# A change to a kernel

A Trainium2 kernel in Tile for eight cores. Each change is traced through the code before it is run; then its result is given, and at the end why.

## The inputs

From the reference program:

~~~python
D_MODEL = 1024
BATCH = 1
SEQ = 512
DEPTH = 1
HEAD_DIM = 64
N_HEADS = D_MODEL // HEAD_DIM
ML_HEADS = N_HEADS // 4
FOX_HEADS = (N_HEADS - ML_HEADS) // 2
MOBA_HEADS = N_HEADS - ML_HEADS - FOX_HEADS
FOX_W = FOX_HEADS * HEAD_DIM
ML_W = ML_HEADS * HEAD_DIM
MOBA_W = MOBA_HEADS * HEAD_DIM
Q_BLOCK = 128
ML_CHUNK = 64
ML_CONV = 4
MOBA_BLOCK = 256
MOBA_TOPK = 3
ALIBI_MAX = 8.0
D_FF = ((8 * D_MODEL // 3 + 255) // 256) * 256
EPS = 1e-6
SPLIT_SIZES = (FOX_W, FOX_W, FOX_W, FOX_HEADS,
               ML_W, ML_W, ML_W, ML_HEADS, ML_HEADS, ML_W,
               MOBA_W, MOBA_W, MOBA_W)
IN_COLS = sum(SPLIT_SIZES)
kernel_name = 'hybrid_fox_mlstm_moba_block'
_drawn_inputs = setup_float32
def setup_float32(seed: int = 0) -> dict:
    key = jax.random.key(0)
    ks = jax.random.split(key, 22)
    n = jax.random.normal
    f32 = jnp.float32
    return {
        'x': n(ks[0], (BATCH, SEQ, D_MODEL), f32),
        'c': n(ks[1], (BATCH, D_MODEL), f32),
        'w_ada': n(ks[2], (DEPTH, D_MODEL, 6 * D_MODEL), f32) * (0.5 * D_MODEL ** -0.5),
        'b_ada': n(ks[3], (DEPTH, 6 * D_MODEL), f32) * 0.01,
        'norm1_g': 1.0 + 0.02 * n(ks[4], (DEPTH, D_MODEL), f32),
        'norm2_g': 1.0 + 0.02 * n(ks[5], (DEPTH, D_MODEL), f32),
        'w_in': n(ks[6], (DEPTH, D_MODEL, IN_COLS), f32) * D_MODEL ** -0.5,
        'fox_f_bias': 2.0 + 0.1 * n(ks[7], (DEPTH, FOX_HEADS), f32),
        'fox_q_g': 1.0 + 0.02 * n(ks[8], (DEPTH, HEAD_DIM), f32),
        'fox_k_g': 1.0 + 0.02 * n(ks[9], (DEPTH, HEAD_DIM), f32),
        'ml_conv_w': n(ks[10], (DEPTH, ML_CONV, 2 * ML_W), f32) * ML_CONV ** -0.5,
        'ml_conv_b': 0.01 * n(ks[11], (DEPTH, 2 * ML_W), f32),
        'ml_i_bias': 0.1 * n(ks[12], (DEPTH, ML_HEADS), f32),
        'ml_f_bias': 3.0 + 0.1 * n(ks[13], (DEPTH, ML_HEADS), f32),
        'ml_h_g': 1.0 + 0.02 * n(ks[14], (DEPTH, ML_W), f32),
        'moba_q_g': 1.0 + 0.02 * n(ks[15], (DEPTH, HEAD_DIM), f32),
        'moba_k_g': 1.0 + 0.02 * n(ks[16], (DEPTH, HEAD_DIM), f32),
        'w_out': n(ks[17], (DEPTH, D_MODEL, D_MODEL), f32) * D_MODEL ** -0.5,
        'w_gate_up': n(ks[18], (DEPTH, D_MODEL, 2 * D_FF), f32) * D_MODEL ** -0.5,
        'w_down': n(ks[19], (DEPTH, D_FF, D_MODEL), f32) * D_FF ** -0.5,
    }
def setup_float32(seed=0):
    import zlib
    import numpy as np
    out = dict(_drawn_inputs(seed))
    spreads = {}
    factors = {'b_ada': 5.728,
     'norm1_g': 8.0,
     'norm2_g': 8.0,
     'fox_f_bias': 8.0,
     'fox_q_g': 8.0,
     'fox_k_g': 8.0,
     'ml_conv_b': 64.0,
     'ml_i_bias': 64.0,
     'ml_f_bias': 8.0,
     'ml_h_g': 51.671,
     'moba_q_g': 8.0,
     'moba_k_g': 8.0}
    for name, (base, spread) in spreads.items():
        noise = np.random.default_rng([zlib.crc32(name.encode()), seed]).standard_normal(out[name].shape)
        drawn = base * np.exp(spread * noise) if base else spread * noise
        out[name] = __import__('jax').numpy.asarray(drawn.astype(out[name].dtype))
    for name, factor in factors.items():
        out[name] = (out[name] * factor).astype(out[name].dtype)
    return out
def setup_inputs():
    return {k: jnp.asarray(v).astype(jnp.bfloat16) for k, v in setup_float32(0).items()}
~~~

## The kernel

This version passes the check below.

~~~python
import numpy as np
import ml_dtypes
from concourse import mybir
import concourse.bass as bass
BF = mybir.dt.bfloat16
F = mybir.dt.float32
H = mybir.dt.float16
A = mybir.AluOpType
ACT = mybir.ActivationFunctionType
X = mybir.AxisListType.X
EN = mybir.EngineType
G = [list(range(8))]
CORES = ("core_a", "core_b", "hbm")
EPS = 1e-6
NEG = -1e30
def input_shard_spec():
    return {
        "w_ada": (None, CORES, None),
        "c": (None, CORES),
        "x": (None, CORES, None),
    }
def _const_tables():
    i = np.arange(128)
    ident = np.eye(128)
    mask_nat = np.where(i[None, :] > i[:, None], NEG, 0.0)
    bf = np.concatenate([ident, mask_nat, mask_nat.T], 1).astype(ml_dtypes.bfloat16)
    pair = ((i[:, None] % 64) == (i[None, :] % 64)).astype(np.float32)
    tri = (i[:, None] <= i[None, :]).astype(np.float32)
    mask_t = np.where(i[:, None] > i[None, :], -NEG, 0.0)
    f = np.concatenate([np.eye(128), tri, mask_t], 1).astype(np.float32)
    slopes = 2.0 ** (-8.0 * np.arange(1, 7) / 6.0)
    core = np.zeros((8, 128, 10), np.float32)
    for p in range(8):
        if p < 3:
            core[p, :, 0] = 1.0
            core[p, :, 1] = -1.0 / 16
        elif p < 6:
            for tb in range(4):
                for h in range(2):
                    core[p, :, 2 + tb * 2 + h] = slopes[2 * (p - 3) + h] * (tb * 128 + i) / 16
    return bf, pair, f, core
def kernel(tc, ins, outs):
    nc = tc.nc
    out = outs[0]
    pe, ve, ac, po, sp = nc.tensor, nc.vector, nc.scalar, nc.gpsimd, nc.sync
    bf_np, pair_np, f_np, core_np = _const_tables()
    bf_t = nc.inline_tensor(bf_np)
    pair_t = nc.inline_tensor(pair_np)
    f_t = nc.inline_tensor(f_np)
    core_t = nc.inline_tensor(core_np)
    pid = nc.partition_id()
    sync_dep = mybir.DependencyInfo(mybir.DependencyClass.Sync, mybir.DependencyReason.DATA)
    def gate(d, on):
        tc.add_manual_dep(d.ins, on.ins.name, sync_dep, reason="load held behind an exchange")
    def exchange(*sends):
        with tc.collective(replica_groups=G, shared_outs=[o for _, o, _ in sends], sems=len(sends)) as cc:
            incs = []
            for sem, (kind, o, i) in zip(cc.sems, sends):
                pat = {"repeat": "R p f -> S p R f"} if kind == "gather" else {"rearrange": "R p S f -> S p R f"}
                incs.append(cc.remote_dma_broadcast_einops(o, i, remote_sem=sem, **pat))
            for sem, inc, (_, o, _) in zip(cc.sems, incs, sends):
                cc.wait_inc(sem, inc, acquire=[o])
    with tc.sbuf_pool(name="sb", bufs=1) as sb, tc.psum_pool(name="ps", bufs=1) as pp, \
            tc.manual_schedule(engines={EN.PE, EN.DVE, EN.Activation, EN.Pool, EN.SP}):
        def bank(i, shape, dt, name):
            return pp.tile(shape, dt, tag=f"b{i}", name=name)
        def T(shape, dt, name):
            return sb.tile(shape, dt, name=name)
        wada = T([128, 6144], BF, "wada")
        wa = ins["w_ada"][0]
        ccol = T([128, 1], BF, "ccol")
        xo = T([128, 512], BF, "xo")
        pair_f = T([128, 128], F, "pair_f")
        cb = T([128, 384], BF, "cb")
        rows = T([64, 128], BF, "rows")
        sp.dma_start(out=xo[0:64, :], in_=ins["x"][0][:, 0:512])
        ac.dma_start(out=xo[64:128, :], in_=ins["x"][0][:, 512:1024])
        po.dma_start(out=pair_f[:], in_=pair_t[:, :])
        ac.preload_act_table_set("natural_log_exp_and_others")
        sp.dma_start(out=ccol[:], in_=ins["c"].rearrange("o k -> k o"))
        po.dma_start(out=cb[:], in_=bf_t[:, :])
        sp.dma_start(out=wada[:, 0:2048], in_=wa[:, 0:2048])
        po.dma_start(out=rows[0:48, :], in_=ins["b_ada"][0].rearrange("(j p) -> j p", p=128))
        po.dma_start(out=rows[48:56, :], in_=ins["norm1_g"][0].rearrange("(j p) -> j p", p=128))
        po.dma_start(out=rows[56:64, :], in_=ins["norm2_g"][0].rearrange("(j p) -> j p", p=128))
        w_in = ins["w_in"][0].rearrange("(c p) n -> p c n", p=128)
        p3 = pid // 3
        p6 = pid // 6
        pm3 = pid % 3
        wq = T([128, 8, 512], BF, "wq")
        wg = T([128, 8, 6], BF, "wg")
        g_off = nc.s_assert_within(pm3 * 2 + p6 * 774 + 1152, 0, 3336)
        sp.dma_start(out=wg[:], in_=w_in[:, :, bass.ds(g_off, 6)])
        q_off = nc.s_assert_within(pid * 128 + p3 * 1806 - p6 * 3222, 0, 3342 - 128)
        sp.dma_start(out=wq[:, :, 0:128], in_=w_in[:, :, bass.ds(q_off, 128)])
        pm2 = pid % 2
        ct = T([128, 10], F, "ct")
        sp.dma_start(out=ct[:], in_=core_t[bass.ds(pid, 1), :, :].rearrange("a p f -> p (a f)"))
        gb = T([128, 6], BF, "gb")
        sp.dma_start(out=gb[:, 0:2], in_=ins["fox_f_bias"][0:1, bass.ds(pm3 * 2, 2)].to_broadcast([128, 2]))
        sp.dma_start(out=gb[:, 2:4], in_=ins["ml_f_bias"][0:1, bass.ds(pm2 * 2, 2)].to_broadcast([128, 2]))
        sp.dma_start(out=gb[:, 4:6], in_=ins["ml_i_bias"][0:1, bass.ds(pm2 * 2, 2)].to_broadcast([128, 2]))
        k_off = nc.s_assert_within(pid * 128 + p3 * 1806 - p6 * 3350 + 384, 0, 3342 - 128)
        v_off = nc.s_assert_within(pid * 128 + p3 * 1806 - p6 * 3478 + 768, 0, 3342 - 128)
        o_off = nc.s_assert_within(pm2 * 128 + 1934, 0, 3342 - 128)
        ident = cb[:, 0:128]
        mask_nat = cb[:, 128:256]
        mask_kq = cb[:, 256:384]
        epsc = T([128, 1], F, "epsc")
        ve.memset(epsc[:], EPS)
        wrm = T([128, 512], BF, "wrm")
        ve.memset(wrm[:], 0.0)
        ones_f = T([128, 128], F, "ones_f")
        ve.memset(ones_f[:], 1.0)
        zf = T([128, 1], F, "zf")
        ve.memset(zf[:], 0.0)
        def warm(n, bk, name):
            wb = bank(bk, [128, 512], F, name)
            for _ in range(n):
                pe.matmul(wb[:], wrm[:, 0:128], wrm[:], start=True, stop=True)
        junk = T([128, 512], BF, "junk")
        ss = T([128, 1], F, "ss")
        ac.activation(out=junk[:], in_=xo[:], func=ACT.Square, accum_out=ss[:])
        small = bank(7, [128, 512], F, "small0")
        pe.matmul(small[:, 0:1], pair_f[:], ss[:], start=True, stop=True)
        sce = T([128, 1], F, "sce")
        ac.activation(out=sce[:], in_=ccol[:], func=ACT.Exp, scale=-1.0)
        rr = T([128, 1], F, "rr")
        ac.activation(out=rr[:], in_=small[:, 0:1], func=ACT.Ln, scale=1.0 / 1024, bias=epsc[:])
        ac.activation(out=rr[:], in_=rr[:], func=ACT.Exp, scale=-0.5)
        sc1p = T([128, 1], F, "sc1p")
        ve.tensor_scalar(out=sc1p[:], in0=sce[:], scalar1=1.0, scalar2=None, op0=A.add)
        scr = T([128, 1], F, "scr")
        ve.reciprocal(out=scr[:], in_=sc1p[:])
        sct = T([128, 1], BF, "sct")
        ve.tensor_tensor(out=sct[:], in0=ccol[:], in1=scr[:], op=A.mult)
        ident_h = T([128, 128], H, "ident_h")
        ve.tensor_copy(out=ident_h[:], in_=ident)
        xn = T([128, 512], H, "xn")
        ve.tensor_scalar(out=xn[:], in0=xo[:], scalar1=rr[:], scalar2=None, op0=A.mult)
        xT = bank(1, [128, 4, 128], H, "xT")
        for j in range(4):
            pe.transpose(xT[:, j, :], xn[:, j * 128:(j + 1) * 128], ident_h[:])
        ms1 = T([128, 16], F, "ms1")
        for j in range(16):
            pe.matmul(small[:, 16 + j:17 + j], wada[:, j * 128:(j + 1) * 128], sct[:], start=True, stop=True)
        xs = T([128, 4, 128], H, "xs")
        ve.tensor_copy(out=xs[:, 0:2, :], in_=xT[:, 0:2, :])
        ve.tensor_copy(out=ms1[:], in_=small[:, 16:32])
        last_xs = ve.tensor_copy(out=xs[:, 2:4, :], in_=xT[:, 2:4, :])
        vps = bank(2, [128, 64], BF, "vps")
        pe.transpose(vps[:], rows[:], ident[0:64, 0:64])
        vecs = T([128, 64], F, "vecs")
        ve.tensor_copy(out=vecs[:], in_=vps[:])
        warm(8, 0, "wrm0")
        mg1 = T([128, 8, 16], F, "mg1")
        xg = T([128, 2, 8, 256], H, "xg")
        exchange(("gather", mg1[:], ms1[:]), *(("gather", xg[:, a], xs[:, 2 * a:2 * a + 2, :].rearrange("p j t -> p (j t)")) for a in range(2)))
        gate(sp.dma_start(out=wq[:, :, 128:256], in_=w_in[:, :, bass.ds(k_off, 128)]), last_xs)
        cf = T([128, 384], F, "cf")
        sp.dma_start(out=cf[:], in_=f_t[:, :])
        sp.dma_start(out=wq[:, :, 256:384], in_=w_in[:, :, bass.ds(v_off, 128)])
        gains = T([64, 4], BF, "gains")
        for n, nm in enumerate(("fox_q_g", "fox_k_g", "moba_q_g", "moba_k_g")):
            sp.dma_start(out=gains[:, n:n + 1], in_=ins[nm].rearrange("o k -> k o"))
        cvw = T([128, 2, 4], BF, "cvw")
        cvb = T([128, 2], BF, "cvb")
        for t in range(2):
            sp.dma_start(out=cvw[:, t, :], in_=ins["ml_conv_w"][0].rearrange("j c -> c j")[bass.ds(pm2 * 128 + t * 256, 128), :])
            sp.dma_start(out=cvb[:, t:t + 1], in_=ins["ml_conv_b"].rearrange("o k -> k o")[bass.ds(pm2 * 128 + t * 256, 128), :])
        sp.dma_start(out=wq[:, :, 384:512], in_=w_in[:, :, bass.ds(o_off, 128)])
        hg = T([128, 128], BF, "hg")
        sp.dma_start(out=hg[:], in_=ins["ml_h_g"][0:1, bass.ds(pm2 * 128, 128)].to_broadcast([128, 128]))
        sp.dma_start(out=wada[:, 2048:4096], in_=wa[:, 2048:4096])
        sp.dma_start(out=wada[:, 4096:6144], in_=wa[:, 4096:6144])
        wo = T([128, 8, 1024], BF, "wo")
        w_out = ins["w_out"][0]
        chunk_row = [0, 128, 256, 640, 768, 896, 384, 512]
        for ch in range(8):
            sp.dma_start(out=wo[:, ch, :], in_=w_out[chunk_row[ch]:chunk_row[ch] + 128, :])
        KA = ((0, 4, 1, 5), (2, 6, 3, 7))
        KO = KA[0] + KA[1]
        wgu = T([128, 8, 2, 352], BF, "wgu")
        wgu_d = ins["w_gate_up"][0].rearrange("(c p) (t n) -> c p t n", p=128, t=2)
        gu_off = nc.s_assert_within(pid * 352, 0, 2816 - 352)
        def load_gu(n):
            return sp.dma_start(out=wgu[:, KO[n]], in_=wgu_d[KO[n]][:, :, bass.ds(gu_off, 352)])
        for n in range(4):
            load_gu(n)
        wd = T([128, 3, 8, 1024], BF, "wd")
        w_down = ins["w_down"][0].rearrange("(r q) n -> q r n", r=8)
        MT = ((0, 128), (128, 128), (256, 96))
        wd_list = [(j, r) for j in range(3) for r in range(8)]
        def load_wd(n):
            j, r = wd_list[n]
            q0, qn = MT[j]
            return sp.dma_start(out=wd[0:qn, j, r, :], in_=w_down[q0:q0 + qn, r, :])
        ident_f = cf[:, 0:128]
        tri_f = cf[:, 128:256]
        mask_t = cf[:, 256:384]
        qk = T([128, 4, 2, 2, 67], H, "qk")
        rawp = T([128, 2, 515], BF, "rawp")
        vaug = T([128, 4, 2, 66], BF, "vaug")
        kg = T([128, 1], F, "kg")
        mr1 = T([128, 16], F, "mr1")
        mod1 = T([128, 16], F, "mod1")
        a1 = T([128, 8], F, "a1")
        hnT = T([128, 8, 512], H, "hnT")
        NWARM = (5, 5)
        ve.memset(qk[:, :, 0, :, 64:65], 0.0)
        ve.memset(qk[:, :, 0, :, 65:67], 1.0)
        ve.memset(qk[:, :, 1, :, 64:65], 1.0)
        ve.memset(rawp[:, :, 0:3], 0.0)
        ve.memset(vaug[:, :, :, 64:65], 1.0)
        ve.memset(kg[:], 1.0)
        def front(arm):
            warm(NWARM[arm], 0, f"wrmb{arm}")
            ve.tensor_reduce(out=mr1[:], in_=mg1[:].rearrange("p r f -> p f r"), op=A.add, axis=X)
            ve.tensor_tensor(out=mod1[:], in0=mr1[:], in1=vecs[:, 0:16], op=A.add)
            ve.scalar_tensor_tensor(out=a1[:], in0=mod1[:, 8:16], scalar=1.0, in1=vecs[:, 48:56], op0=A.add, op1=A.mult)
            for a in range(2):
                for n, ch in enumerate(KA[a]):
                    o_ = hnT[:, ch, :].rearrange("p (r t) -> p r t", r=8)
                    i_ = xg[:, a, :, n * 64:(n + 1) * 64]
                    if n < 3:
                        ve.tensor_scalar(out=o_, in0=i_, scalar1=a1[:, ch:ch + 1], scalar2=mod1[:, ch:ch + 1], op0=A.mult, op1=A.add)
                    else:
                        ac.activation(out=o_, in_=i_, func=ACT.Identity, scale=a1[:, ch:ch + 1], bias=mod1[:, ch:ch + 1])
        yT = T([128, 512], BF, "yT")
        yn = T([128, 4, 128], BF, "yn")
        ms2 = T([128, 32], F, "ms2")
        def gates(small):
            for tb in range(4):
                for n, kk in enumerate(KO):
                    pe.matmul(small[:, tb * 6:tb * 6 + 6], hnT[:, kk, tb * 128:(tb + 1) * 128], wg[:, kk, :], start=(n == 0), stop=(n == 7))
            return small[:, 0:24].rearrange("p (a b) -> p a b", a=4)
        def mod2_partial(small):
            for j in range(32):
                pe.matmul(small[:, 64 + j:65 + j], wada[:, (16 + j) * 128:(17 + j) * 128], sct[:], start=True, stop=True)
        class LogSig:
            def __init__(self, T, fx, pre):
                self.mn = T([128, 4, 2], F, pre + "mn")
                ve.tensor_scalar(out=self.mn[:], in0=fx[:], scalar1=0.0, scalar2=None, op0=A.min)
                na = T([128, 4, 2], F, pre + "na")
                ve.scalar_tensor_tensor(out=na[:], in0=self.mn[:], scalar=2.0, in1=fx[:], op0=A.mult, op1=A.subtract)
                ex = T([128, 4, 2], F, pre + "ex")
                ac.activation(out=ex[:], in_=na[:], func=ACT.Exp)
                self.l1 = T([128, 4, 2], F, pre + "l1")
                ac.activation(out=self.l1[:], in_=ex[:], func=ACT.Ln, bias=1.0)
                self.lf = T([128, 4, 2], F, pre + "lf")
                self.pf = T([128, 3, 2], F, pre + "pf")
            def prefix(self):
                lf, pf = self.lf, self.pf
                ve.tensor_tensor(out=lf[:], in0=self.mn[:], in1=self.l1[:], op=A.subtract)
                ve.tensor_copy(out=pf[:, 0, :], in_=lf[:, 0, :])
                ve.tensor_tensor(out=pf[:, 1, :], in0=lf[:, 0, :], in1=lf[:, 1, :], op=A.add)
                ve.tensor_tensor(out=pf[:, 2, :], in0=pf[:, 1, :], in1=lf[:, 2, :], op=A.add)
            def cumsum(self, small):
                cum = small[:, 32:40].rearrange("p (a b) -> p a b", a=4)
                pe.matmul(cum, tri_f, self.lf[:], start=True, stop=False)
                pe.matmul(cum[:, 1:4, :], ones_f[:], self.pf[:], start=False, stop=True)
                return cum
        with tc.If(pid > 5, preferred_fallthrough_block=True), tc.sbuf_pool(name="sm", bufs=1, reuse_waits="tile") as sa:
            def TA(shape, dt, name):
                return sa.tile(shape, dt, name=name)
            front(1)
            small = bank(7, [128, 512], F, "small2")
            fg = gates(small)
            fx = TA([128, 4, 2], F, "mfx")
            ve.tensor_tensor(out=fx[:], in0=fg[:, :, 4:6], in1=gb[:, 2:4].unsqueeze(1).to_broadcast([128, 4, 2]), op=A.add)
            ls = LogSig(TA, fx, "m")
            ac.preload_act_table_set("exp_and_others")
            ix = TA([128, 4, 2], F, "mix")
            ve.tensor_tensor(out=ix[:], in0=fg[:, :, 0:2], in1=gb[:, 4:6].unsqueeze(1).to_broadcast([128, 4, 2]), op=A.add)
            ls.prefix()
            def raw_proj(t):
                raw = bank(t, [128, 512], F, f"raw{t}")
                for n, kk in enumerate(KO):
                    pe.matmul(raw[:], wq[:, kk, t * 128:(t + 1) * 128], hnT[:, kk, :], start=(n == 0), stop=(n == 7))
                if t == 0:
                    ve.tensor_copy(out=rawp[:, t, 3:515], in_=raw[:])
                else:
                    ac.copy(out=rawp[:, t, 3:515], in_=raw[:])
            raw_proj(0)
            cum = ls.cumsum(small)
            Fc = TA([128, 4, 2], F, "Fc")
            ve.tensor_copy(out=Fc[:], in_=cum)
            u = TA([128, 4, 2], F, "u")
            ve.tensor_tensor(out=u[:], in0=ix[:], in1=Fc[:], op=A.subtract)
            u16 = TA([128, 2, 2, 4], H, "u16")
            u16f = TA([128, 2, 4], F, "u16f")
            ve.tensor_scalar(out=u16f[:], in0=u[:].rearrange("p t h -> p h t"), scalar1=1.0 / 16, scalar2=None, op0=A.mult)
            ve.tensor_copy(out=u16[:, 0], in_=u16f[:])
            ve.tensor_tensor(out=u16[:, 1], in0=u16f[:], in1=u16[:, 0], op=A.subtract)
            ident16 = TA([128, 128], H, "ident16")
            ve.tensor_scalar(out=ident16[:], in0=ident, scalar1=16.0, scalar2=None, op0=A.mult)
            cvwf = TA([128, 10], F, "cvwf")
            ve.tensor_copy(out=cvwf[:, 0:8], in_=cvw[:].rearrange("p t j -> p (t j)"))
            ve.tensor_copy(out=cvwf[:, 8:10], in_=cvb[:])
            cdg = TA([128, 10, 128], BF, "cdg")
            one_b = TA([128, 1], BF, "one_b")
            ve.memset(one_b[:], 1.0)
            cln = TA([128, 2], F, "cln")
            ve.memset(cln[:, 0:1], float(np.log(EPS)))
            ve.memset(cln[:, 1:2], 1e-36)
            for j in range(10):
                ve.tensor_scalar(out=cdg[:, j, :], in0=ident, scalar1=cvwf[:, j:j + 1], scalar2=None, op0=A.mult)
            raw_proj(1)
            Mb = [TA([128, 512], F, f"Mb{h}") for h in range(2)]
            Md = [TA([128, 4, 128], F, f"Md{h}") for h in range(2)]
            Um = [TA([128, 4, 128], F, f"Um{h}") for h in range(2)]
            for h in range(2):
                po.tensor_tensor(out=Um[h][:], in0=mask_t.unsqueeze(1).to_broadcast([128, 4, 128]), in1=u[:, :, h:h + 1].to_broadcast([128, 4, 128]), op=A.subtract)
            def running_max(h):
                ub = bank(5 + h, [128, 512], F, f"ub{h}")
                for tb in range(4):
                    for part in range(2):
                        pe.matmul(ub[:, tb * 128:(tb + 1) * 128], u16[:, part, h, tb:tb + 1].to_broadcast([128, 128]), ident16[:], start=(part == 0), stop=(part == 1))
                ve.tensor_tensor_scan(out=Mb[h][:], data0=ub[:], data1=zf[:].to_broadcast([128, 512]), initial=0.0, op0=A.max, op1=A.max)
                po.tensor_tensor(out=Md[h][:], in0=Mb[h][:].rearrange("p (a b) -> p a b", a=4), in1=Um[h][:], op=A.add)
            cvs = []
            cth = []
            qkb = []
            def conv(t):
                cv = bank(2 + t, [128, 512], F, f"cv{t}")
                for j in range(4):
                    pe.matmul(cv[:], cdg[:, t * 4 + j, :], rawp[:, t, j:j + 512], start=(j == 0), stop=False)
                pe.matmul(cv[:], cdg[:, 8 + t, :], one_b[:].to_broadcast([128, 512]), start=False, stop=True)
                cvs.append(cv)
            def conv_tanh(t):
                th_ = TA([128, 512], F, f"cth{t}")
                ac.activation(out=th_[:], in_=cvs[t][:], func=ACT.Tanh, scale=0.5)
                cth.append(th_)
            def conv_silu(t):
                qb_ = TA([128, 512], BF, f"mq{t}")
                ve.scalar_tensor_tensor(out=qb_[:], in0=cth[t][:], scalar=1.0, in1=cvs[t][:], op0=A.add, op1=A.mult)
                qkb.append(qb_)
            D = [TA([128, 4, 512], H, f"D{h}") for h in range(2)]
            Dd = [TA([128, 4, 128], H, f"Dd{h}") for h in range(2)]
            PT = [TA([128, 4, 512], BF, f"mPT{h}") for h in range(2)]
            th = TA([128, 4, 128], F, "th")
            go = TA([128, 4, 128], H, "go")
            hgo = TA([128, 4, 2, 64], F, "hgo")
            hsq = TA([128, 4, 2, 65], F, "hsq")
            hss = TA([128, 4, 2], F, "hss")
            zz = TA([128, 4, 2], F, "zz")
            rz = TA([128, 4, 2], F, "rz")
            def vo(tb):
                ps = bank((4, 0, 6, 4)[tb], [128, 256], F, f"vo{tb}")
                for n, kk in enumerate(KO):
                    pe.matmul(ps[:], hnT[:, kk, tb * 128:(tb + 1) * 128], wq[:, kk, 256:512], start=(n == 0), stop=(n == 7))
                return ps
            def vo_out(tb, ps):
                ac.copy(out=vaug[:, tb, :, 0:64], in_=ps[:, 0:128].rearrange("p (h d) -> p h d", h=2))
                ac.activation(out=th[:, tb, :], in_=ps[:, 128:256], func=ACT.Tanh, scale=0.5)
            def decay_off(h):
                for sbk in range(3):
                    ac.activation(out=D[h][:, sbk, (sbk + 1) * 128:512], in_=Mb[h][:, (sbk + 1) * 128:512], func=ACT.Exp, scale=-1.0, bias=u[:, sbk, h:h + 1])
            def decay_diag(h):
                ac.activation(out=Dd[h][:], in_=Md[h][:], func=ACT.Exp, scale=-1.0)
            def scores(h, sbk, bk):
                s = bank(bk, [128, 512], F, f"ms{sbk}{h}")
                pe.matmul(s[:, sbk * 128:512], qkb[1][h * 64:(h + 1) * 64, sbk * 128:(sbk + 1) * 128], qkb[0][h * 64:(h + 1) * 64, sbk * 128:512], start=True, stop=True)
                if sbk < 3:
                    ve.scalar_tensor_tensor(out=PT[h][:, sbk, (sbk + 1) * 128:512], in0=s[:, (sbk + 1) * 128:512], scalar=0.125 / 4, in1=D[h][:, sbk, (sbk + 1) * 128:512], op0=A.mult, op1=A.mult)
                ve.scalar_tensor_tensor(out=PT[h][:, sbk, sbk * 128:(sbk + 1) * 128], in0=s[:, sbk * 128:(sbk + 1) * 128], scalar=0.125 / 4, in1=Dd[h][:, sbk, :], op0=A.mult, op1=A.mult)
            running_max(0)
            running_max(1)
            conv(0)
            conv(1)
            conv_tanh(0)
            conv_silu(0)
            decay_off(0)
            conv_tanh(1)
            conv_silu(1)
            decay_diag(0)
            v0 = vo(0)
            for sbk in range(4):
                scores(0, sbk, (1, 2, 3, 5)[sbk])
            v1 = vo(1)
            decay_off(1)
            decay_diag(1)
            mncol = small[:, 48:56].rearrange("p (h t) -> p t h", h=2)
            for h in range(2):
                for tb in range(4):
                    pe.matmul(small[:, 48 + h * 4 + tb:49 + h * 4 + tb], Mb[h][0:1, tb * 128:(tb + 1) * 128], ident_f[0:1, 0:1], start=True, stop=True)
            v2 = vo(2)
            for sbk in range(4):
                scores(1, sbk, (1, 2, 3, 5)[sbk])
            vo_out(0, v0)
            v3 = vo(3)
            for tb, ps in ((1, v1), (2, v2), (3, v3)):
                vo_out(tb, ps)
            ac.preload_act_table_set("natural_log_exp_and_others")
            hps = [bank((0, 1)[h], [128, 4, 66], F, f"mhps{h}") for h in range(2)]
            def weigh(h):
                for jb in range(4):
                    for sbk in range(jb + 1):
                        pe.matmul(hps[h][:, jb, 0:65], PT[h][:, sbk, jb * 128:(jb + 1) * 128], vaug[:, sbk, h, 0:65], start=(sbk == 0), stop=(sbk == jb))
                ac.activation(out=hsq[:, :, h, :], in_=hps[h][:, :, 0:65], func=ACT.Square)
            weigh(0)
            weigh(1)
            mod2_partial(small)
            ms_ = TA([128, 4, 2], F, "msum")
            ve.tensor_tensor(out=ms_[:], in0=mncol, in1=Fc[:], op=A.add)
            em2 = TA([128, 4, 2], F, "em2")
            ac.activation(out=em2[:], in_=ms_[:], func=ACT.Exp, scale=-2.0, bias=cln[:, 0:1])
            ve.scalar_tensor_tensor(out=go[:], in0=th[:], scalar=1.0, in1=hg[:].unsqueeze(1).to_broadcast([128, 4, 128]), op0=A.add, op1=A.mult)
            for h in range(2):
                ve.tensor_reduce(out=hss[:, :, h], in_=hsq[:, :, h, 0:64], op=A.add, axis=X)
            ve.scalar_tensor_tensor(out=zz[:], in0=hsq[:, :, :, 64], scalar=EPS, in1=em2[:], op0=A.mult, op1=A.max)
            ve.scalar_tensor_tensor(out=zz[:], in0=hss[:], scalar=1.0 / 64, in1=zz[:], op0=A.mult, op1=A.add)
            ac.activation(out=rz[:], in_=zz[:], func=ACT.Ln, bias=cln[:, 1:2])
            ac.activation(out=rz[:], in_=rz[:], func=ACT.Exp, scale=-0.5)
            for h in range(2):
                ve.scalar_tensor_tensor(out=hgo[:, :, h, :], in0=hps[h][:, :, 0:64], scalar=0.5, in1=go[:, :, h * 64:(h + 1) * 64], op0=A.mult, op1=A.mult)
            for a in range(2):
                aa = slice(2 * a, 2 * a + 2)
                ve.tensor_tensor(out=yn[:, aa].rearrange("p t (h d) -> p t h d", h=2), in0=hgo[:, aa], in1=rz[:, aa].unsqueeze(3).to_broadcast([128, 2, 2, 64]), op=A.mult)
            ac.copy(out=ms2[:], in_=small[:, 64:96])
        with tc.If(pid < 6, preferred_fallthrough_block=True), tc.sbuf_pool(name="sa", bufs=1, reuse_waits="tile") as sa:
            def TA(shape, dt, name):
                return sa.tile(shape, dt, name=name)
            front(0)
            small = bank(7, [128, 512], F, "small1")
            fg = gates(small)
            fx = TA([128, 4, 2], F, "fx")
            ve.tensor_tensor(out=fx[:], in0=fg[:, :, 0:2], in1=gb[:, 0:2].unsqueeze(1).to_broadcast([128, 4, 2]), op=A.add)
            ls = LogSig(TA, fx, "s")
            gp = TA([64, 2], F, "gp")
            ve.tensor_tensor(out=gp[:, 0:1], in0=gains[:, 0:1], in1=gains[:, 1:2], op=A.mult)
            ve.tensor_tensor(out=gp[:, 1:2], in0=gains[:, 2:3], in1=gains[:, 3:4], op=A.mult)
            gd = TA([64, 1], F, "gd")
            ve.tensor_tensor(out=gd[:], in0=gp[:, 0:1], in1=gp[:, 1:2], op=A.subtract)
            gs = TA([64, 1], F, "gs")
            ve.scalar_tensor_tensor(out=gs[:], in0=gd[:], scalar=ct[0:64, 0:1], in1=gp[:, 1:2], op0=A.mult, op1=A.add)
            ve.tensor_scalar(out=kg[0:64, :], in0=gs[:], scalar1=0.125 / 16, scalar2=None, op0=A.mult)
            sq = TA([128, 4, 256], F, "sq")
            ssq = TA([128, 4, 4], F, "ssq")
            lq = TA([128, 4, 4], F, "lq")
            rq = TA([128, 4, 4], F, "rq")
            qkT = [bank(2 + h, [128, 2, 512], H, f"qkT{h}") for h in range(2)]
            qks_all = TA([128, 2, 2, 512], H, "qks")
            qks = [qks_all[:, h] for h in range(2)]
            ips = {}
            ips = {}
            def in_proj(tb):
                ps = ips[tb] = bank((0, 1, 4, 5)[tb], [128, 256], F, f"ips{tb}")
                for n, kk in enumerate(KO):
                    pe.matmul(ps[:], hnT[:, kk, tb * 128:(tb + 1) * 128], wq[:, kk, 0:256], start=(n == 0), stop=(n == 7))
            def stats(tb):
                ps = ips[tb]
                ac.activation(out=sq[:, tb, :], in_=ps[:, 0:256], func=ACT.Square)
                ve.tensor_reduce(out=ssq[:, tb, :], in_=sq[:, tb, :].rearrange("p (g d) -> p g d", g=4), op=A.add, axis=X)
                ac.activation(out=lq[:, tb, :], in_=ssq[:, tb, :], func=ACT.Ln, scale=1.0 / 64, bias=epsc[:])
                ac.activation(out=rq[:, tb, :], in_=lq[:, tb, :], func=ACT.Exp, scale=-0.5)
            vps_ = []
            def v_proj(tb):
                if not vps_:
                    vps_.append(bank(6, [128, 4, 128], F, "vproj"))
                for n, kk in enumerate(KO):
                    pe.matmul(vps_[0][:, tb, :], hnT[:, kk, tb * 128:(tb + 1) * 128], wq[:, kk, 256:384], start=(n == 0), stop=(n == 7))
            def scale_qk(tb):
                ve.tensor_tensor(out=qk[:, tb].rearrange("p t h d -> p (t h) d")[:, :, 0:64], in0=ips[tb][:, 0:256].rearrange("p (g d) -> p g d", g=4), in1=rq[:, tb, :].unsqueeze(2).to_broadcast([128, 4, 64]), op=A.mult)
            def trans(tb):
                for h in range(2):
                    for t in range(2):
                        pe.transpose(qkT[h][0:67, t, tb * 128:(tb + 1) * 128], qk[:, tb, t, h, :], ident_h[:])
            def evac(a):
                for h in range(2):
                    ac.copy(out=qks[h][0:67, 0, a * 256:(a + 1) * 256], in_=qkT[h][0:67, 0, a * 256:(a + 1) * 256])
                    ve.tensor_scalar(out=qks[h][0:67, 1, a * 256:(a + 1) * 256], in0=qkT[h][0:67, 1, a * 256:(a + 1) * 256], scalar1=kg[0:67, :], scalar2=None, op0=A.mult)
            nmq = TA([128, 4, 2], H, "nmq")
            sbank = {}
            def row_mm(qb, h, bk):
                N = (qb + 1) * 128
                s = sbank[qb, h] = bank(bk, [128, 512], F, f"s{qb}{h}")
                pe.matmul(s[:, 0:N], qks[h][0:67, 0, qb * 128:(qb + 1) * 128], qks[h][0:67, 1, 0:N], start=True, stop=False)
                pe.matmul(s[:, N - 128:N], ident, mask_nat, start=False, stop=True)
            def row_red(qb, h):
                ve.tensor_reduce(out=nmq[:, qb, h:h + 1], in_=sbank[qb, h][:, 0:(qb + 1) * 128], op=A.max, axis=X, negate=True)
            def max_t(a, hs, bk, name):
                mrow = bank(bk, [128, 2, 512], H, name)
                for h in hs:
                    for qb in (2 * a, 2 * a + 1):
                        pe.transpose(mrow[64:65, h, (qb % 2) * 128:(qb % 2 + 1) * 128], nmq[:, qb, h:h + 1], ident_h[:])
                return mrow
            def max_copy(a, hs, mrow):
                hh = slice(hs[0], hs[-1] + 1)
                ve.tensor_copy(out=qks_all[64:65, hh, 0, a * 256:(a + 1) * 256], in_=mrow[64:65, hh, 0:256])
            def probs(h, kbs, a, bk, name):
                tot = sum(min(256, (2 * a + 2 - kb) * 128) for kb in kbs)
                s = bank(bk, [128, 512], F, "t" + name)
                o = 0
                pos = {}
                for kb in kbs:
                    q0 = max(kb, 2 * a)
                    n = (2 * a + 2 - q0) * 128
                    diag = kb >= 2 * a
                    pe.matmul(s[:, o:o + n], qks[h][0:67, 1, kb * 128:(kb + 1) * 128], qks[h][0:67, 0, q0 * 128:q0 * 128 + n], start=True, stop=not diag)
                    if diag:
                        pe.matmul(s[:, o:o + 128], ident, mask_kq, start=False, stop=True)
                    for i in range(n // 128):
                        pos[(q0 + i, kb)] = o + i * 128
                    o += n
                P = TA([128, o], BF, name)
                ac.activation(out=P[:], in_=s[:, 0:o], func=ACT.Exp, scale=16.0)
                return {key: P[:, c:c + 128] for key, c in pos.items()}
            hps = {}
            rl = TA([128, 2, 4], F, "rl")
            def weigh(h, a, blocks):
                for qb in (2 * a, 2 * a + 1):
                    for kb in range(qb + 1):
                        pe.matmul(hps[h][:, qb, 0:65], blocks[(qb, kb)], vaug[:, kb, h, 0:65], start=(kb == 0), stop=(kb == qb))
                qs = slice(2 * a, 2 * a + 2)
                ve.reciprocal(out=rl[:, h, qs], in_=hps[h][:, qs, 64])
                ve.tensor_tensor(out=yn[:, qs, h * 64:(h + 1) * 64], in0=hps[h][:, qs, 0:64], in1=rl[:, h, qs].unsqueeze(2).to_broadcast([128, 2, 64]), op=A.mult)
            in_proj(0)
            ls.prefix()
            stats(0)
            in_proj(1)
            cum = ls.cumsum(small)
            scale_qk(0)
            stats(1)
            ncum = TA([128, 4, 2], F, "ncum")
            ve.scalar_tensor_tensor(out=ncum[:], in0=cum, scalar=ct[:, 1:2], in1=ct[:, 2:10].rearrange("p (a b) -> p a b", a=4), op0=A.mult, op1=A.add)
            r1 = TA([128, 4, 2], F, "r1")
            ve.tensor_copy(out=qk[:, :, 1, :, 65], in_=ncum[:])
            ve.tensor_tensor(out=r1[:], in0=ncum[:], in1=qk[:, :, 1, :, 65], op=A.subtract)
            ve.tensor_copy(out=qk[:, :, 1, :, 66], in_=r1[:])
            scale_qk(1)
            in_proj(2)
            stats(2)
            trans(0)
            trans(1)
            in_proj(3)
            scale_qk(2)
            evac(0)
            trans(2)
            row_mm(0, 0, 0)
            row_mm(0, 1, 1)
            row_mm(1, 0, 4)
            for tb in range(3):
                v_proj(tb)
            row_mm(1, 1, 0)
            stats(3)
            row_red(0, 0)
            row_red(0, 1)
            scale_qk(3)
            row_red(1, 0)
            row_red(1, 1)
            trans(3)
            evac(1)
            mA = max_t(0, (0, 1), 2, "mrowA")
            row_mm(2, 0, 0)
            row_mm(3, 0, 1)
            row_mm(2, 1, 4)
            row_mm(3, 1, 5)
            v_proj(3)
            max_copy(0, (0, 1), mA)
            row_red(2, 0)
            row_red(3, 0)
            bA0 = probs(0, (0, 1), 0, 3, "PA0")
            mB = max_t(1, (0,), 2, "mrowB")
            row_red(2, 1)
            max_copy(1, (0,), mB)
            row_red(3, 1)
            bA1 = probs(1, (0, 1), 0, 3, "PA1")
            ac.copy(out=vaug[:, :, :, 0:64], in_=vps_[0][:].rearrange("p t (h d) -> p t h d", h=2))
            bB0 = probs(0, (0, 1), 1, 0, "PB0")
            bB0.update(probs(0, (2, 3), 1, 1, "PC0"))
            mod2_partial(small)
            mC = max_t(1, (1,), 2, "mrowC")
            max_copy(1, (1,), mC)
            bB1 = probs(1, (0, 1), 1, 4, "PB1")
            bB1.update(probs(1, (2, 3), 1, 5, "PC1"))
            ac.copy(out=ms2[:], in_=small[:, 64:96])
            hps = {h: bank((6, 3)[h], [128, 4, 66], F, f"hps{h}") for h in range(2)}
            weigh(0, 0, bA0)
            weigh(1, 0, bA1)
            weigh(0, 1, bB0)
            weigh(1, 1, bB1)
        yps = [bank((4, 7)[a], [128, 256], BF, f"yps{a}") for a in range(2)]
        for a in range(2):
            for i in range(2):
                pe.transpose(yps[a][:, i * 128:(i + 1) * 128], yn[:, 2 * a + i, :], ident)
        ac.copy(out=yT[:, 0:256], in_=yps[0][:])
        arm_done = ve.tensor_copy(out=yT[:, 256:512], in_=yps[1][:])
        yall = T([128, 8, 64], BF, "yall")
        mg2 = T([128, 8, 32], F, "mg2")
        exchange(("all2all", yall[:], yT[:].rearrange("p (s t) -> p s t", s=8)), ("gather", mg2[:], ms2[:]))
        gate(load_gu(4), arm_done)
        for n in range(5, 8):
            load_gu(n)
        NW = 7
        for n in range(NW):
            load_wd(n)
        warm(4, 5, "wrm2")
        ops = [bank(c, [128, 256], F, f"ops{c}") for c in range(2)]
        def out_proj(c):
            for ch in range(8):
                for hf in range(2):
                    pe.matmul(ops[c][hf * 64:(hf + 1) * 64, :], yall[:, ch, :], wo[:, ch, hf * 512 + c * 256:hf * 512 + c * 256 + 256], start=(ch == 0), stop=(ch == 7))
        mr2 = T([128, 32], F, "mr2")
        ve.tensor_reduce(out=mr2[:], in_=mg2[:].rearrange("p r f -> p f r"), op=A.add, axis=X)
        mod2 = T([128, 32], F, "mod2")
        ve.tensor_tensor(out=mod2[:], in0=mr2[:], in1=vecs[:, 16:48], op=A.add)
        m2h = T([128, 32], H, "m2h")
        ve.tensor_copy(out=m2h[:], in_=mod2[:])
        ve.scalar_tensor_tensor(out=m2h[:, 16:24], in0=mod2[:, 16:24], scalar=1.0, in1=vecs[:, 56:64], op0=A.add, op1=A.mult)
        def row_bcast(n, bk):
            gps = bank(bk, [128, 512], F, f"gps{n}")
            for ch in range(8):
                hf = ch // 4
                pe.matmul(gps[hf * 64:(hf + 1) * 64, (ch % 4) * 128:(ch % 4 + 1) * 128], m2h[:, n * 8 + ch:n * 8 + ch + 1].to_broadcast([128, 64]), ident_h[:], start=True, stop=True)
            return gps
        def in_sbuf(gps, n):
            gt = T([128, 512], F, f"gt{n}")
            ac.copy(out=gt[:], in_=gps[:])
            return gt
        out_proj(0)
        g1 = in_sbuf(row_bcast(0, 2), 0)
        out_proj(1)
        a2p = row_bcast(2, 3)
        b2p = row_bcast(1, 4)
        g2p = row_bcast(3, 5)
        x2 = T([128, 512], F, "x2")
        x2a = T([128, 512], F, "x2a")
        s2 = T([128, 2], F, "s2")
        for c in range(2):
            cs = slice(c * 256, (c + 1) * 256)
            ve.tensor_tensor(out=x2[:, cs], in0=ops[c][:], in1=g1[:, cs], op=A.mult)
            ve.tensor_tensor(out=x2[:, cs], in0=x2[:, cs], in1=xo[:, cs], op=A.add)
            ac.activation(out=junk[:, cs], in_=x2[:, cs], func=ACT.Square, accum_out=s2[:, c:c + 1])
        s2p = bank(6, [128, 1], F, "s2p")
        for c in range(2):
            pe.matmul(s2p[:], pair_f[:], s2[:, c:c + 1], start=(c == 0), stop=(c == 1))
        ve.tensor_tensor(out=x2a[:], in0=x2[:], in1=a2p[:], op=A.mult)
        r2_ = T([128, 1], F, "r2_")
        ac.activation(out=r2_[:], in_=s2p[:], func=ACT.Ln, scale=1.0 / 1024, bias=epsc[:])
        ac.activation(out=r2_[:], in_=r2_[:], func=ACT.Exp, scale=-0.5)
        hmn = T([128, 512], BF, "hmn")
        tps = [bank(7 - c, [128, 2, 128], BF, f"tps{c}") for c in range(2)]
        hm = T([128, 2, 256], BF, "hm")
        hall = T([128, 2, 8, 256], BF, "hall")
        for c in range(2):
            cs = slice(c * 256, (c + 1) * 256)
            ve.scalar_tensor_tensor(out=hmn[:, cs], in0=x2a[:, cs], scalar=r2_[:], in1=b2p[:, cs], op0=A.mult, op1=A.add)
            for j in (2 * c, 2 * c + 1):
                pe.transpose(tps[c][:, j - 2 * c, :], hmn[:, j * 128:(j + 1) * 128], ident)
        for c in range(2):
            src = tps[c][:].rearrange("p a b -> p (a b)")
            if c == 0:
                ac.copy(out=hm[:, c, :], in_=src)
            else:
                last_hm = ve.tensor_copy(out=hm[:, c, :], in_=src)
        ac.preload_act_table_set("silu_and_others")
        g2 = in_sbuf(g2p, 3)
        exchange(*(("gather", hall[:, c], hm[:, c, :]) for c in range(2)))
        gate(load_wd(NW), last_hm)
        for n in range(NW + 1, 24):
            load_wd(n)
        warm(6, 6, "wrm3")
        hT = T([128, 3, 512], BF, "hT")
        hd = T([128, 3, 8, 64], BF, "hd")
        pgu = [[bank(2 * m + t, [128, 512], F, f"pgu{m}{t}") for t in range(2)] for m in range(3)]
        for a in range(2):
            for m, (q0, qn) in enumerate(MT):
                for t in range(2):
                    for n, kk in enumerate(KA[a]):
                        pe.matmul(pgu[m][t][0:qn, :], wgu[:, kk, t, q0:q0 + qn], hall[:, a, :, n * 64:(n + 1) * 64], start=(a == 0 and n == 0), stop=(a == 1 and n == 3))
                if a == 1:
                    sg = T([128, 512], BF, f"sg{m}")
                    ac.activation(out=sg[0:qn, :], in_=pgu[m][0][0:qn, :], func=ACT.Silu)
                    ve.tensor_tensor(out=hT[0:qn, m, :], in0=pgu[m][1][0:qn, :], in1=sg[0:qn, :], op=A.mult)
                    exchange(("all2all", hd[0:qn, m], hT[0:qn, m, :].rearrange("p (s t) -> p s t", s=8)))
        dps = [bank(6 + c, [128, 256], F, f"dps{c}") for c in range(2)]
        def down(m, c):
            qn = MT[m][1]
            for r in range(8):
                for hf in range(2):
                    pe.matmul(dps[c][hf * 64:(hf + 1) * 64, :], hd[0:qn, m, r, :], wd[0:qn, m, r, hf * 512 + c * 256:hf * 512 + c * 256 + 256], start=(m == 0 and r == 0), stop=(m == 2 and r == 7))
        for m in range(2):
            for c in range(2):
                down(m, c)
        fo = T([128, 512], F, "fo")
        fb = T([128, 512], BF, "fb")
        fin = hall
        ov = out[0].rearrange("(r t) (h c f) -> h c t r f", r=8, h=2, c=2)
        for c in range(2):
            cs = slice(c * 256, (c + 1) * 256)
            down(2, c)
            ve.tensor_tensor(out=fo[:, cs], in0=dps[c][:], in1=g2[:, cs], op=A.mult)
            ve.tensor_tensor(out=fb[:, cs], in0=fo[:, cs], in1=x2[:, cs], op=A.add)
        exchange(*(("gather", fin[:, c], fb[:, c * 256:(c + 1) * 256]) for c in range(2)))
        for c in range(2):
            for hf in range(2):
                (sp, ac)[hf].dma_start(out=ov[hf, c], in_=fin[hf * 64:(hf + 1) * 64, c])
~~~

## The check

Each version is built for the chip and then run in the instruction-level simulator with its race detector on. The run must end, and the outputs must be finite and agree with the reference within bounds. A version can fail by a data race, a semaphore race, a deadlock, NaN or inf, wrong values, a read of memory that it has not written, or a refusal by the build. The simulator fills memory that was never written with NaN and refuses most reads of bytes that still belong to an earlier tile. Tile gives a tile its slot at its first write; tiles of one tag take their slots in the order in which the code first writes them, while other ready work may be reordered; a deadlock over slots is found when the kernel is built.

## Change 1, to the kernel above

~~~diff
--- before.py
+++ after.py
@@ -375,15 +375,13 @@
             conv_silu(1)
             decay_diag(0)
             v0 = vo(0)
+            v1 = vo(1)
             for sbk in range(4):
                 scores(0, sbk, (1, 2, 3, 5)[sbk])
-            v1 = vo(1)
             decay_off(1)
             decay_diag(1)
-            mncol = small[:, 48:56].rearrange("p (h t) -> p t h", h=2)
             for h in range(2):
-                for tb in range(4):
-                    pe.matmul(small[:, 48 + h * 4 + tb:49 + h * 4 + tb], Mb[h][0:1, tb * 128:(tb + 1) * 128], ident_f[0:1, 0:1], start=True, stop=True)
+                po.tensor_tensor(out=Um[h][:], in0=Mb[h][:].rearrange("p (a b) -> p a b", a=4), in1=ident_f.unsqueeze(1).to_broadcast([128, 4, 128]), op=A.mult)
             v2 = vo(2)
             for sbk in range(4):
                 scores(1, sbk, (1, 2, 3, 5)[sbk])
@@ -402,10 +400,13 @@
             weigh(1)
             mod2_partial(small)
             ms_ = TA([128, 4, 2], F, "msum")
-            ve.tensor_tensor(out=ms_[:], in0=mncol, in1=Fc[:], op=A.add)
+            Mn = TA([128, 4, 2], F, "Mn")
+            for h in range(2):
+                ve.tensor_reduce(out=Mn[:, :, h], in_=Um[h][:], op=A.add, axis=X)
+            ve.tensor_tensor(out=ms_[:], in0=Mn[:], in1=Fc[:], op=A.add)
             em2 = TA([128, 4, 2], F, "em2")
             ac.activation(out=em2[:], in_=ms_[:], func=ACT.Exp, scale=-2.0, bias=cln[:, 0:1])
-            ve.scalar_tensor_tensor(out=go[:], in0=th[:], scalar=1.0, in1=hg[:].unsqueeze(1).to_broadcast([128, 4, 128]), op0=A.add, op1=A.mult)
+            po.scalar_tensor_tensor(out=go[:], in0=th[:], scalar=1.0, in1=hg[:].unsqueeze(1).to_broadcast([128, 4, 128]), op0=A.add, op1=A.mult)
             for h in range(2):
                 ve.tensor_reduce(out=hss[:, :, h], in_=hsq[:, :, h, 0:64], op=A.add, axis=X)
             ve.scalar_tensor_tensor(out=zz[:], in0=hsq[:, :, :, 64], scalar=EPS, in1=em2[:], op0=A.mult, op1=A.max)
~~~

### Trace

1. The diff, in order.
 - `v1 = vo(1)` moves ahead of the four `scores(0, ...)` calls; tag b0, [128,256] F.
 - `mncol` and its eight matmuls into `small[:, 48:56]` (bank 7) go. In their place two Pool `tensor_tensor` mults write `Um[h]` from `Mb[h]` and `ident_f`.
 - `Mn` [128,4,2] F is new; two DVE reduces fill it from `Um[h]`, and `ms_` reads it.
 - The `go` computation moves from DVE to Pool.

2. Does the moved `vo(1)` upset the slots? In this arm b0 is first written by `wrmb1`, then `raw0`, then `vo1`, then `mhps0`. b4 holds `vo0` then `vo3`; b6 holds `ub1` then `vo2`. The scores use b1, b2, b3, b5. The order within each tag is unchanged. `vo1` needs `raw0` released, and its reader is the DVE copy into `rawp[:, 0, 3:515]`, issued before the conversions. That copy depends on nothing later, so no cycle forms.

3. `vo1` now sits full while scores run on b1, b2, b3, b5. Its reader is `vo_out(1)` on ACT, after `decay_off(1)` and `decay_diag(1)`, whose inputs come from head 1's scan, `u` and Pool. PE reaches `vo(3)` after `vo_out(0, v0)`, which needs only `v0`. Nothing waits on the bank-0 tile before `mhps0`, written after `vo_out(1)`. No slot cycle.

4. Does anything still read columns 48:56 of `small`? The only reader was the `msum` line, now on `Mn`. `mod2_partial` writes 64 to 95 and `ms2` copies 64:96. Every such matmul has start=True and completes in one instruction, so the loss of eight earlier matmuls leaves no accumulation depending on them.

5. Are the values the same? `running_max` builds `ub` with `u16[...]to_broadcast([128,128])` as stationary and `ident16` as moving: out[m,n] = 16·u16[n] for every m. Thus the scan gives the same row on all partitions. The old matmul gave out[m] = Mb[0, tb·128+m]. The new product keeps Mb[p, tb·128+j] only at j = p, and the reduce gives Mn[p,tb,h] = Mb[p, tb·128+p]. At tb=0, p=0: column 0; tb=2, p=5: column 261; tb=3, p=127: column 511. They match. The scan starts at 0.0 and takes maxima of finite numbers, so zeros times them add nothing.

6. Is `Um` still wanted when overwritten? It held mask minus u, including 1e30, and its sole reader was `Md[h]` on Pool in `running_max(h)`. Both calls precede the new mults. In and out partitions coincide, so each Q7 core meets its own bytes, and Tile tracks the reuse. The whole 4×128 is rewritten, leaving no 1e30 in the sum.

7. Are inputs ready? `Mb[h]` comes from the DVE scan, `ident_f` from the `cf` load already used for `tri_f`. The Trainium skill's GPSIMD page forbids it PSUM; `Mb`, `ident_f`, `Um` are all SBUF. Shapes: [128,4,128] three times. The reduce to `Mn[:, :, h]` is [128,4], strided by 2, fp32 throughout, so no low-precision sum. Tile places the Pool-to-DVE wait.

8. The Pool `scalar_tensor_tensor`: `th` F, `hg` BF broadcast, `go` fp16, all SBUF. `th` is filled for tb 0..3 by `vo_out` before this line, `hg` by its load. The next reader is the DVE `hgo`, per head, tracked across engines. Is the instruction legal on Pool? The Trainium skill does not say for this form; it describes general elementwise work there. This remains the open point.

9. Space: `Mn` adds 32 bytes. Main pool with 32-byte rounding: 165,088 bytes (wd 49,152, wo 16,384, wada 12,288, wgu 11,264, wq, hnT, xg, hall 8,192 each, the rest 43,232). The `sm` pool: small tiles and cdg 3,328, Mb/Md/Um 12,288, cth 4,096, mq 2,048, D 8,192, Dd 2,048, PT 8,192, th 2,048, go 1,024, hgo 2,048, hsq 2,080, stats 160; 47,552. Total 212,640; with `Mn` 212,672 against about 208 KiB, or about 212,800. It fits by little more than 100 bytes.

10. Pool queue: Md(1), mult 0, mult 1, then `go` waiting on ACT's last tanh. ACT's tanh waits on none of these mults. No cycle.

11. Weighing: the riskiest new access is the overwrite of `Um[h]`, closed by `Md[h]` reading it earlier on Pool. A refusal of the Pool three-operand form is the residual doubt. The forecast is a pass.

Verdict before the run: it passes the check (chance of passing: 82 in 100).

### Result

The version was refused by the build.

~~~text
ValueError: I-718: Engine Pool is invalid for TensorScalarPtr instruction. Must be DVE. A scalar_tensor_tensor runs only on the Vector engine (DVE), and the compiler refuses the program. Use nc.vector.scalar_tensor_tensor
~~~

## Trying a fix

I-718 refuses the TensorScalarPtr instruction on engine Pool: a scalar_tensor_tensor runs only on the Vector engine. The change turned the line for `go` from `ve.scalar_tensor_tensor` into `po.scalar_tensor_tensor`; it is the only call of that form on `po`, since the `Md`, `Um` and new `Mb` times `ident_f` lines are all `po.tensor_tensor`. Step 8 left this legality open. A repair has to compute (th + 1) * hg with a form that Pool takes. Returning the line to `ve` would build, but would give up the move. Two `po.tensor_tensor` calls keep it: the first adds the all-ones tile `ones_f` to `th` in place, the second multiplies by `hg` into `go`. `th` has no other reader, so the in-place sum needs no new tile.

~~~diff
--- before.py
+++ after.py
@@ -407,5 +407,6 @@
             em2 = TA([128, 4, 2], F, "em2")
             ac.activation(out=em2[:], in_=ms_[:], func=ACT.Exp, scale=-2.0, bias=cln[:, 0:1])
-            po.scalar_tensor_tensor(out=go[:], in0=th[:], scalar=1.0, in1=hg[:].unsqueeze(1).to_broadcast([128, 4, 128]), op0=A.add, op1=A.mult)
+            po.tensor_tensor(out=th[:], in0=th[:], in1=ones_f[:].unsqueeze(1).to_broadcast([128, 4, 128]), op=A.add)
+            po.tensor_tensor(out=go[:], in0=th[:], in1=hg[:].unsqueeze(1).to_broadcast([128, 4, 128]), op=A.mult)
             for h in range(2):
                 ve.tensor_reduce(out=hss[:, :, h], in_=hsq[:, :, h, 0:64], op=A.add, axis=X)
~~~

Both Pool instructions are `tensor_tensor`, the form that already builds for `Md` and `Um`, with operands in SBUF and equal partitions. The sum stays fp32 until the product is written to fp16 `go`, so values are unchanged. Space stays at 212,672 of about 212,800 bytes. The risks are the bf16 `hg` beside fp32 `th` in one Pool instruction, and a fault behind the refusal, such as the thin space margin. A pass is likely. Chance of passing: 87 in 100.

The patched version passed the check.

The run confirms that Pool accepts both `po.tensor_tensor` forms, mixed fp32 and bf16 operands included, and that the version fits and agrees with the reference; it was not run on a chip. The patch cures the fault and keeps the work for `go` on Pool. It gives up the single fused instruction and overwrites `th`. The code shows no second `po.scalar_tensor_tensor` to mend.

## Why change 1 failed

The rule that decides the case comes from the build's message: the fused three-operand form belongs to the Vector engine, wherever its operands lie. The rule that keeps GpSimd out of PSUM was respected and plays no part. Before the change this line was protected because it was issued on `ve`, as is every other `scalar_tensor_tensor` in the kernel.

On a chip. The build refuses this version, so no program exists and nothing reaches a chip.

The trace in hindsight. Step 8 went wrong. It asked "Is the instruction legal on Pool?" and left that as "the open point"; step 11 then shrank it to "residual doubt" and forecast a pass. General statements about elementwise work were allowed to stand for a check of the instruction form.

The printed kernel held a hint short of proof. Every `scalar_tensor_tensor` before the change is on `ve`, while Pool's only compute instructions are `po.tensor_tensor`, in `Um[h]` and `Md[h]`. Step 7 checked Pool operands by memory and shape, which suits `tensor_tensor` but does not settle the fused form.

Steps 5, 6 and 9 hold: the diagonal selection, the reuse of `Um` and the space total. The patched version keeps all three as they were and passed.

To carry over. When a change moves an instruction from the Vector engine to Pool, check the instruction form itself as well as the memory of its operands: `scalar_tensor_tensor` is refused on Pool even with every operand in SBUF, while the `tensor_tensor` multiplications beside it were accepted.
